# A change to a kernel

A Trainium2 kernel in raw Bass. Each change is traced through the code before it is run; then its result is given, and at the end why.

## The inputs

From the reference program:

~~~python
D_MODEL = 1024
BATCH = 1
SEQ = 512
DEPTH = 1
GRID_W = 64
CTX_LEN = 256
RET_HEADS = 8
RET_QK_DIM = 64
RET_V_DIM = 128
RET_QK_WIDTH = RET_HEADS * RET_QK_DIM
RET_V_WIDTH = RET_HEADS * RET_V_DIM
CHUNK = 128
ROPE_BASE = 10000.0
FOURIER_GROUPS = 4
FOURIER_GROUP_DIM = 128
FOURIER_WIDTH = FOURIER_GROUPS * FOURIER_GROUP_DIM
Q_OFF = 0
K_OFF = Q_OFF + RET_QK_WIDTH
V_OFF = K_OFF + RET_QK_WIDTH
G_OFF = V_OFF + RET_V_WIDTH
F_OFF = G_OFF + RET_V_WIDTH
IN_COLS = F_OFF + FOURIER_WIDTH
N_BRANCHES = 2
FFN_DIM = 2816
CONV_W = 3
N_MOD = 6
EPS = 1e-6
A_GROUPS = 8
A_WIDTH = 1024
A_GROUP_DIM = A_WIDTH // A_GROUPS
N_HEADS = 16
N_KV_HEADS = 4
HEAD_DIM = 64
B_WIDTH = N_HEADS * HEAD_DIM
KV_WIDTH = N_KV_HEADS * HEAD_DIM
WINDOW = 128
BLOCK = 128
N_EXPERTS = 16
CAPACITY_FACTOR = 2
D_EXPERT = 2048
OFF_U = 0
OFF_VA = OFF_U + A_WIDTH
OFF_Q = OFF_VA + A_WIDTH
OFF_K = OFF_Q + B_WIDTH
OFF_VB = OFF_K + KV_WIDTH
OFF_GATE = OFF_VB + KV_WIDTH
_drawn_inputs = setup_inputs
def setup_inputs(seed=0):
    out = dict(first_inputs(seed))
    for name, value in second_inputs(seed + 1).items():
        if name != "x":
            out[name + "_2"] = value
    return out
def setup_inputs(seed=0):
    import zlib
    import numpy as np
    out = dict(_drawn_inputs(seed))
    spreads = {}
    factors = {'b_mod': 4.787,
     'norm1_w': 4.223,
     'b_branch_gate': 8.0,
     'norm2_w': 3.28,
     'conv_b': 8.0,
     'ctx_2': 8.0,
     'c_ctx_2': 6.144,
     'b_ada_2': 5.752,
     'norm1_g_2': 8.0,
     'b_merge_gate_2': 8.0,
     'gmlp_ln_g_2': 8.0,
     'gmlp_ln_b_2': 8.0,
     'b_spatial_2': 8.0,
     'attn_sink_2': 8.0,
     'w_proj_b_2': 3.289,
     'norm2_g_2': 8.0}
    for name, (base, spread) in spreads.items():
        noise = np.random.default_rng([zlib.crc32(name.encode()), seed]).standard_normal(out[name].shape)
        drawn = base * np.exp(spread * noise) if base else spread * noise
        out[name] = __import__('jax').numpy.asarray(drawn.astype(out[name].dtype))
    for name, factor in factors.items():
        out[name] = (out[name] * factor).astype(out[name].dtype)
    return out
~~~

## The kernel

This version passes the check below. Parts that the changes do not touch are left out, as marked.

~~~python
from contextlib import ExitStack
import numpy as np
import concourse.bass as bass
from concourse import mybir
F32 = mybir.dt.float32
F32R = mybir.dt.float32r
ALU = mybir.AluOpType
ACT = mybir.ActivationFunctionType
AX = mybir.AxisListType
P = 128
D = 1024
KT = D // P
L = 512
# ... lines 14 to 27 left out
FG = 4
# ... lines 29 to 41 left out
CONST = {}
# ... lines 43 to 53 left out
def masked(n):
    return [(0, 0)] * (n > 0) + [(min(n, 1) + 1, 1)] * (n < TT - 1)
ACT_TURNS = 3
PE_MODS = 4
# ... lines 58 to 64 stand in the diff
    return sum(min(window(j)[4], ACT_TURNS) if by == "A" else max(window(j)[4] - ACT_TURNS, 0)
               for j in range(i))
class Banks:
    def __init__(self):
        self.tiles, self.where, self.units = [], {}, []
    def add(self, name, by, width=1):
        if width == 2 and len(self.units) % 2:
            self.units.append(None)
        i = len(self.tiles)
        assert name not in self.where, name
        nth = sum(1 for t in self.tiles if t[1] == by) + 1
        self.tiles.append((name, by, len(self.units), nth, width))
        self.where[name] = i
        self.units += [i] * width
    def skip(self, n):
        self.units += [None] * n
# ... lines 81 to 92 left out
def plan_banks():
# ... lines 94 to 104 left out
    for c in range(PE_MODS):
        b.add(("mod1", c), "A")
        b.add(("mod1", "T", c), "D")
        if c in (1, 2):
            b.skip(6)
# ... lines 110 to 115 left out
    b.skip(1)
# ... lines 117 to 137 left out
                b.add(("var", j - 1, g), "A")
    b.skip(2)
    for n in range(KT):
        b.add(("g", n), "A")
# ... lines 142 to 149 stand in the diff
    for n in range(KT):
        b.add(("out1", n), "D")
    norm("n2")
    for j in range(UPN):
# ... lines 154 to 185 left out
    b.skip(4)
    b.add(("vc2", 1), "A")
    b.skip(4)
# ... lines 189 to 204 left out
def build_two_blocks(nc, x, c, ctx, w_mod, w_in, ret_decay_f, ret_decay_b, w_ret_out, w_four_out,
# ... lines 206 to 208 left out
                     consts, rope, dft_len, dft_dim, dist, vectors, ctx_t, w_mod_rows, out):
    banks = plan_banks()
    es = ExitStack()
    with es:
# ... lines 213 to 231 left out
        ps = es.enter_context(nc.psum_tensor("ps", [P, 8 * 512], F32))
# ... lines 233 to 237 left out
        def at(off, *dims, rounded=False):
            n = int(np.prod(dims))
            assert off + n <= AW, (off, n)
            v = (arena_r if rounded else arena)[:, off:off + n]
            if len(dims) == 2:
                v = v.rearrange("p (a b) -> p a b", a=dims[0])
            if len(dims) == 3:
                v = v.rearrange("p (a b c) -> p a b c", a=dims[0], b=dims[1])
            if len(dims) == 4:
                v = v.rearrange("p (a b c d) -> p a b c d", a=dims[0], b=dims[1], c=dims[2])
            return v
        def slot(i, k):
            return slots[i % SLOTS][:, :].rearrange("p (k n) -> p k n", k=k)
        names = """landed0 landed1 landed2 landed3 landed4 landed5 landed6 landed7 chunk_free tile_full freed_a freed_d consts_in
            vecs_in half_low x_squared_odd ctx_in ctx_t_in first_mods bcast_in dve_chain pool_chain ones_ready silu_ready mods_ready high_ready low_ready
            loads_turn merged_high merged_low branch_high branch_low act_high act_low h_plain
            h_rounded h4_ready sq_ready sum_ready quarter_high final_ready root_ready ctx_squared x_squared g_quarter recip_ready scaled h_ready rope_cos rope_in q_ready kw_ready
            decay_ready qdec_ready dist_in table_in table_arg table_exp table_ready o_square g_ready
            merged_ready pair_in0 pair_in1 pair_in2 pair_in3 up_halves_in conv_mid gelu_ready act_ready ln_ready ln_stats ln_root ya_ready exp_done
# ... lines 257 to 263 stand in the diff
        def tile(name):
            w = banks.tiles[banks.where[name]][4]
            k = banks.bank(name)
            return ps[:, k * 512:k * 512 + 512 * w]
        filled = []
        def claim(pe, name):
            for by, count in banks.before(name):
                pe.wait_ge(FREED[by], count)
            return tile(name)
        def fill(name, last):
            assert banks.where[name] == len(filled), name
            filled.append(name)
            last.then_inc(S["tile_full"], 1)
        def wait_full(eng, name):
            eng.wait_ge(S["tile_full"], banks.where[name] + 1)
            return tile(name)
        evacuated = {"A": 0, "D": 0}
        def free(name, by, last):
            _, b, _, nth, _ = banks.tiles[banks.where[name]]
            evacuated[by] += 1
            assert b == by and nth == evacuated[by], name
            if last is None:
                nc.vector.sem_inc(FREED[by], 1)
            else:
                last.then_inc(FREED[by], 1)
        def wait_freed(eng, name):
            _, by, _, nth, _ = banks.tiles[banks.where[name]]
            eng.wait_ge(FREED[by], nth)
# ... lines 292 to 398 left out
        def wait_spent(sp, n):
            if order[n] in ROW_MODS:
                sp.wait_ge(S["mod_summed"], summed_mods(*order[n]))
            elif order[n] in last_tile:
                sp.wait_ge(S["tile_full"], banks.where[last_tile[order[n]]] + 1)
# ... lines 404 to 409 left out
        branches = {"m1": ((11264, FG), (0, KT)), "m2": ((0, KT), (4096, KT))}
# ... lines 411 to 415 left out
        SUM_TO = {2: 6, 3: 4, 4: 6, 6: 6}
# ... lines 417 to 460 left out
        rinvs = [[at(13440 + 512 * (2 * j + g), L) for g in range(2)] for j in range(2)]
        rinvs += [rinvs[0], [at(17792, L), at(10880, L)]]
        band = at(18304, P)
# ... lines 464 to 473 stand in the diff
        def branch_high(tag, p, k):
            return first_highs[tag][:, k, :] if p == 0 and k < 4 else (h_high, h_low)[p][:, k, :]
        act_highs = [at(14336, 4, L, rounded=True), h_high, h_low, at(11264, 2, L, rounded=True)]
# ... lines 477 to 552 left out
        def _(sp):
# ... lines 554 to 583 left out
            sp.wait_ge(S["tile_full"], banks.where["m2", "proj", "b", 1, 3] + 1)
# ... lines 585 to 595 left out
            for j in range(STEPS):
                for r in range(2):
                    if (j, r) == (STEPS - 1, 1):
                        continue
                    if r == 0:
                        sp.wait_ge(S["half_free"], 2 * j + 2)
# ... lines 602 to 619 left out
            for t in range(TT - 1):
                sp.wait_ge(S["out_ready"], 2 * t + 2)
                sp.dma_start(out[0, t * P:(t + 1) * P, :], out_sb[:, t, :]).then_inc(S["stored"], 16)
            for hh in range(2):
                sp.wait_ge(S["out_ready"], 2 * TT - 1 + hh)
                sp.dma_start(out[0, L - P:L, hh * 512:(hh + 1) * 512],
                             out_sb[:, TT - 1, hh * 512:(hh + 1) * 512]).then_inc(S["stored"], 16)
            sp.wait_ge(S["stored"], 16 * (TT + 1))
        @block.tensor
        def _(pe):
# ... lines 630 to 681 left out
            def norm_step(m, tag, width, k):
                first = SUM_TO.get(m, 0)
# ... lines 684 to 706 left out
            def mod_turn(tag, c):
# ... lines 708 to 712 left out
                fill((tag, "T", c), last)
            def mod_step(tag, c):
                w = slot(landed(pe, (tag, c)), KT)
                t = claim(pe, (tag, c))
# ... lines 717 to 720 left out
                fill((tag, c), last)
            def merge(tag):
                ready = 0 if tag == "m1" else FG + KT
                for i, (kind, part, nq) in enumerate(MERGE):
                    name = (tag, kind, part, nq)
                    tiles = [(*name, n) for n in range(4)]
                    if kind == "gate":
                        done = 3 if (tag, i) == ("m2", 0) else 0
                        feature_tiles(name, tiles[done:], h_parts, c0=done * P)
# ... lines 730 to 739 left out
            def route_bias_tile():
                pe.wait_ge(S["router_in"], 16)
                t = claim(pe, "rbias")
# ... lines 743 to 745 left out
                fill("rbias", last)
            def route_step(k):
                if k == 0:
                    pe.wait_ge(S["router_w"], 1)
                r = claim(pe, "router") if k == 0 else tile("router")
# ... lines 751 to 754 left out
                if k == KT - 1:
                    fill("router", last)
            def out_proj(tag, mtag, m, norm_tag):
# ... lines 758 to 762 left out
                for n in range(4, KT):
                    feature_tiles((tag, 1), [(tag, n)], x, c0=n % 4 * P,
# ... lines 765 to 786 left out
            def context_state():
                pe.wait_ge(S["kw_ready"], 4)
                wait_freed(pe, ("vc", 1, CT - 1))
                t = claim(pe, "S").rearrange("p (d j e) -> p d j e", d=2, j=4)
# ... lines 791 to 796 left out
                fill("S", last)
            def half_states():
                wait_freed(pe, ("v", 1, TT - 1))
                wait_freed(pe, ("kt", TT - 1))
                t = claim(pe, "KV").rearrange("p (d j e) -> p d j e", d=2, j=4)
# ... lines 802 to 807 left out
                fill("KV", last)
# ... lines 809 to 817 left out
            def scores(j, c):
                for g in range(2):
                    claim(pe, ("s", j, c, g))
                for i in range(2 * c, 2 * c + 2):
                    for g in range(2):
# ... lines 823 to 826 left out
                        if i % 2:
                            fill(("s", j, c, g), last)
            def weighted(j, g, start):
                t = claim(pe, ("o", j, g)) if start else tile(("o", j, g))
# ... lines 831 to 835 left out
                if not start:
                    fill(("o", j, g), last)
            def carried(j):
# ... lines 839 to 841 left out
                claim(pe, ("o", j, 1))
                for d in range(2):
                    for c in range(2):
                        src = state if c == d else half_state
                        for g in (1, 0):
# ... lines 847 to 850 left out
                            if g == 0 and d + c == 2:
                                fill(("o", j, 0), last)
            def variance(j):
                for g in range(2):
                    wait_freed(pe, ("o", j, g))
                    t = claim(pe, ("var", j, g))
                    fill(("var", j, g), pe.matmul(t, mean_ones[:, 0:P], osqs[g], start=True, stop=True))
# ... lines 858 to 868 left out
                if j:
                    variance(j - 1)
            for n in range(2):
                feature_tiles(("in1", 4 + n), [("g", 4 * n + i) for i in range(4)], h_parts)
# ... lines 873 to 891 stand in the diff
            first_tiles(("up", 0), [("up", 0, n) for n in range(4)], h_parts, "h_ready", 2 * KT)
            for j in range(1, UPN):
                feature_tiles(("up", j), [("up", j, n) for n in range(4)], h_parts)
            for j in range(6):
                kt = 4 if j < 5 else 2
                w = parts_of(("down", j), kt)
                for n in range(KT):
                    t = tile(("down", n)) if j else claim(pe, ("down", n))
# ... lines 900 to 905 left out
                    if j == 5:
                        fill(("down", n), last)
# ... lines 908 to 918 left out
            for i in range(2):
                feature_tiles(("in2", 1), [("u", 4 + i)], h_parts, c0=i * P)
            norm(4, "nf1", L, lambda: feature_tiles(("in2", 1), [("u", 6)], h_parts, c0=2 * P), 6)
            feature_tiles(("in2", 1), [("u", 7)], h_parts, c0=3 * P)
# ... lines 923 to 925 left out
            pe.wait_ge(S["stage2_in"], 16 * 4)
# ... lines 927 to 930 left out
            for cc in range(TT):
                pe.wait_ge(S["ln_ready"], cc + 1)
                for g in range(NG):
                    t = claim(pe, ("mix", g)) if cc == 0 else tile(("mix", g))
                    last = pe.matmul(t[:, cc * P:(cc + 1) * P], va[:, cc, g * P:(g + 1) * P], ws_t[:, g, :],
                                     start=True, stop=True)
                    if cc == TT - 1:
                        fill(("mix", g), last)
            feature_tiles(("in2", 4), [("q2", i) for i in range(1, 4)], h_parts, c0=P)
            feature_tiles(("in2", 5), [("q2", 4 + i) for i in range(4)], h_parts)
            feature_tiles(("in2", 6), [("k2", i) for i in range(2)], h_parts)
            token_tiles(("in2", 6), [("vb", t) for t in range(TT)], h_parts, c0=256, width=256)
            pe.wait_ge(S["h_ready"], 5 * KT)
            feature_tiles(("in2", 6), [("kc2", 1)], hc2_parts, width=LC, c0=P)
            feature_tiles(("in2", 6), [("kc2", 0)], hc2_parts, width=LC)
            token_tiles(("in2", 6), [("vc2", 0)], hc2_parts, c0=256, width=256)
# ... lines 947 to 1015 left out
            def first_gate(n):
                name = ("m2", *MERGE[0])
                feature_tiles(name, [(*name, n)], h_parts, c0=n * P)
# ... lines 1019 to 1022 left out
            for i in range(UNITS + 2):
# ... lines 1024 to 1039 left out
                if i == 0:
                    token_tiles(("in2", 6), [("vc2", 1)], hc2_parts, c0=256, width=256, t0=1)
# ... lines 1042 to 1074 left out
            pe.wait_ge(S["chosen_ready"], 1)
# ... lines 1076 to 1096 left out
            def gather(it, steps=range(STEPS)):
                pe.wait_ge(S["sel_ready"], it + 1)
                for j in steps:
                    for r in range(2):
# ... lines 1101 to 1107 left out
                        elif it == 0 and d == 1:
                            last.then_inc(S["xe_first"], 1)
            def widen(it, j, first, full):
                if it == 0 and first == 0 and j == 0:
                    pe.wait_ge(S["xe_first_kept"], 1)
# ... lines 1113 to 1118 left out
                for r in range(2):
# ... lines 1120 to 1133 left out
                    if it == 0 and first == 0 and r == 0:
                        la.then_inc(S["half_free"], 1)
                        lb.then_inc(S["half_free"], 1)
# ... lines 1137 to 1147 left out
            def weigh(it):
                b0 = weighed_at(it)
                pe.wait_ge(S["hmt_ready"], FQ * it + (FQ if b0 else 2))
                if it == 0:
                    pe.wait_ge(S["rank_masked"], 1)
# ... lines 1153 to 1165 left out
            def spread_rows(it):
                pe.wait_ge(S["x_added"], KT * it)
                for i, src in enumerate((mod_cols2[:, 40:48, 0], cols[:, 3, V1["final"]:V1["final"] + KT])):
# ... lines 1169 to 1171 left out
                    last.then_inc(S["rows_full"], 1)
# ... lines 1173 to 1180 left out
            for it in range(PAIRS):
# ... lines 1182 to 1191 left out
                if it == PAIRS - 1:
                    pe.wait_ge(S["rows_kept"], 4)
# ... lines 1194 to 1233 left out
        def _(act_e):
            A = act_e.activation
            def copy_out(name, dst, func=ACT.Copy, width=512, **kw_):
                t = wait_full(act_e, name)[:, 0:width]
                free(name, "A", A(dst, t, func, **kw_))
# ... lines 1239 to 1279 left out
            def round_h(nth, k, high, src):
                act_e.wait_ge(S["h_plain"], KT * {0: 0, 1: 1, 4: 2}[nth] + k + 1)
                A(high(k, 0, src.shape[2]), src[:, k, :], ACT.Copy).then_inc(S["h_rounded"], 1)
            issued = [0]
            def prepare(name):
                for i in next_splits(issued, name):
# ... lines 1286 to 1291 left out
                    A(slots_r[high_slot(i)][:, 0:n], slots[sl][:, 0:n], ACT.Copy).then_inc(S["high_ready"], 1)
# ... lines 1293 to 1296 left out
            def half_high(kind, i, q):
# ... lines 1298 to 1302 left out
                A(slots_r[high_slot(at_split)][:, c], slots[split[at_split] % RAW][:, c], ACT.Copy).then_inc(
# ... lines 1304 to 1313 left out
            def mod_rows(tag, c):
                if c >= 2:
                    wait_full(act_e, (tag, "T", c - 2))
                copy_out((tag, c), m_sb[:, c % 2, :])
            def rope_raw(tag, i, g, rawbuf, scale):
# ... lines 1319 to 1321 left out
                copy_out((tag, i), rawbuf[i] if g < 8 else rawbuf[:, i % 2, :], ACT.Copy, scale=scale)
            def branch_highs(tag, p, ks):
                for k in ks:
                    A(branch_high(tag, p, k), branch_views[tag][p][:, k, :], ACT.Copy).then_inc(
                        S["branch_high"], 1)
            def merge_gates(tag, vi):
                for i, (kind, part, nq) in enumerate(MERGE):
# ... lines 1329 to 1331 left out
                    if kind == "gate":
                        first = 8 if (tag == "m1") == (part == "a") else 0
                        for n in range(4):
                            if i == 3 and n == 1:
                                if tag == "m1":
                                    wait_freed(act_e, ("z", FG - 1))
# ... lines 1338 to 1341 left out
                            col = V1["b_gate"] + first + 4 * nq + n
                            copy_out((tag, "gate", part, nq, n), merge_views[tag]["ab".index(part)][:, 4 * nq + n, :],
# ... lines 1344 to 1346 left out
                    if i == 4:
                        if tag == "m1":
                            act_e.wait_ge(S["g_ready"], KT)
# ... lines 1350 to 1352 left out
                    if i == 7:
                        wait_full(act_e, (tag, "proj", "a", 1, 3))
                        for k in range(KT):
                            act_e.wait_ge(S["merged_ready"], (0 if tag == "m1" else KT) + k + 1)
                            A(h_high[:, k, :], merge_views[tag][0][:, k, :], ACT.Copy).then_inc(S["merged_high"], 1)
# ... lines 1358 to 1363 left out
            for k in range(0, KT, 2):
# ... lines 1365 to 1368 left out
                copy_out(("xT", k), xT[:, k, :])
# ... lines 1370 to 1390 left out
            A(ea, decay, ACT.Exp).then_inc(S["decay_exp"], 1)
            act_e.wait_ge(S["decay_ready"], 1)
            for d in range(2):
                for t in range(CT):
                    c0 = CONST["age"][0] + 2 * d + t
                    A(ctxw[:, d, t, :], lg[:, 8 * d:8 * d + 8], ACT.Exp, scale=cst[:, c0:c0 + 1]).then_inc(
                        S["decay_exp"], 1)
# ... lines 1398 to 1402 left out
            for t in range(CT):
                copy_out(("kc", t), kc[:, t, :])
# ... lines 1405 to 1411 left out
            def decay_table(h):
                if h >= 4:
                    wait_freed(act_e, ("s", h // 2 - 2, 1, h % 2))
                tb, c0, c1 = tables[h // 2 % 2][h % 2], P, 2 * P
                A(tb[:, 0:c0], dist_sb[:, 0:c0], ACT.Exp, scale=ea[:, 8 + h:9 + h])
                A(tb[:, c1:], dist_sb[:, c1:], ACT.Exp, scale=lg[:, h:h + 1])
                act_e.wait_ge(S["table_arg"], h + 1)
                A(tb[:, c0:c1], tb[:, c0:c1], ACT.Exp).then_inc(S["table_exp"], 1)
            def g_high(q):
# ... lines 1421 to 1426 left out
                A(slots_r[high_slot(g_split)][:, c], slots[split[g_split] % RAW][:, c], ACT.Copy).then_inc(
                    S["g_quarter"], 1)
            def keep_head(j, g):
# ... lines 1430 to 1433 left out
                free(("o", j, g), "A", A(obuf[:, 2 * j + g, :], t, ACT.Copy))
            act_e.wait_ge(S["dist_in"], 32)
# ... lines 1436 to 1439 left out
            A(carry[:, 1, :], qcol[:, 1, :], ACT.Exp, scale=-float(HALF)).then_inc(S["decay_exp"], 1)
# ... lines 1441 to 1443 left out
            for j in range(H1 // 2 + 1):
# ... lines 1445 to 1459 left out
                for g in range(2):
                    if j == 3:
                        act_e.wait_ge(S["o_square"], g + 1)
                    copy_out(("var", j - 1, g), rinvs[j - 1][g], ACT.Sqrt, bias=eps_col)
# ... lines 1464 to 1468 left out
            for n in range(KT):
                if n == 4:
                    prepare(("in1", 5))
                copy_out(("g", n), at(10240 + 512 * n, L), ACT.Silu)
            mod_load("mod1", 5)
            prepare(("in1", 6))
# ... lines 1475 to 1485 stand in the diff
                if k == 0:
                    mod_load("mod1", 11)
                if k == 3:
# ... lines 1489 to 1499 left out
            def round_act(k):
                act_e.wait_ge(S["act_ready"], k + 1 if k < FT - 2 else FT)
                A(act_high(k), act[:, k, :], ACT.Copy).then_inc(S["act_high"], 1)
# ... lines 1503 to 1524 left out
            def first_high(q):
# ... lines 1526 to 1529 left out
                A(slots_r[high_slot(first_in2)][:, c], slots[split[first_in2] % RAW][:, c], ACT.Copy).then_inc(
# ... lines 1531 to 1546 left out
            for k in range(0, KT // 2, 2):
                copy_out(("cT2", k), hc2[:, 2 * k:2 * k + 2, :].rearrange("p a b -> p (a b)"))
# ... lines 1549 to 1553 left out
            for n in range(KT):
# ... lines 1555 to 1561 left out
                copy_out(("u", n), ug[:, n, :], ACT.Gelu_apprx_tanh)
            norm_affine(5, hc2, LC, lambda k: scale_a[:, 1, k:k + 1], lambda k: mod_cols2[:, k, 1:2])
            for hh in range(2):
                prepare(("in2", 2 + hh))
                for t in range(TT):
                    copy_out(("va", hh, t), va[:, t, hh * 512:(hh + 1) * 512], ACT.Gelu_apprx_tanh)
# ... lines 1568 to 1570 left out
            for i in range(2):
                copy_out(("ws", i), ws_t[:, 4 * i:4 * i + 4, :].rearrange("p a b -> p (a b)"))
# ... lines 1573 to 1584 left out
            for t in range(TT):
                copy_out(("vb", t), vb[:, t, :], width=256)
            act_e.wait_ge(S["kdup_ready"], 1)
            t = wait_full(act_e, ("kc2", 0))
            for kv in range(2):
                for o in (0, 64):
                    last = A(kcdup[o:o + 64, kv, :], t[64 * kv:64 * kv + 64, 0:LC], ACT.Copy)
            free(("kc2", 0), "A", last)
            copy_out(("vc2", 0), vcx[:, 0, :], width=256)
# ... lines 1594 to 1613 left out
            def att_keep(i, u):
                act_e.wait_ge(S["at_full"], sum(window(x)[4] for x in range(i)) + u + 1)
                A(prob_ts[i % 2][:, 512 * u:512 * u + 512], ps[:, turn_bank(i, u) * 512:(turn_bank(i, u) + 1) * 512],
                  ACT.Copy).then_inc(S["at_kept_a"], 1)
            def gate_high(q):
# ... lines 1619 to 1623 left out
                last = A(slots_r[high_slot(gate_split)][:, c], slots[split[gate_split] % RAW][:, c], ACT.Copy)
# ... lines 1625 to 1627 left out
            for i in range(UNITS + 1):
# ... lines 1629 to 1631 left out
                if i < UNITS:
                    att_exp(i, 0)
                    if i == 0:
                        copy_out(("vc2", 1), vcx[:, 1, :], width=256)
# ... lines 1636 to 1646 left out
            def keep_tokens(t, hh):
                copy_out(("ht", t, hh), h2_tok[:, t, 512 * hh:512 * hh + 512], scale=recip[:, t:t + 1])
# ... lines 1649 to 1652 left out
            act_e.wait_ge(S["aff_read"], 1)
            free("affT", "A", A(aff_t[0:NE, :], wait_full(act_e, "affT")[0:NE, :], ACT.Copy))
# ... lines 1655 to 1660 left out
            def keep_gathered(it):
                for d in range(4):
                    if it == 0 and d == 0:
                        act_e.wait_ge(S["xe_first"], 1)
# ... lines 1665 to 1669 left out
                    if it == 0 and d == 1:
                        last.then_inc(S["xe_first_kept"], 1)
                last.then_inc(S["xe_low"], 1)
            keep_gathered(0)
            for it in range(PAIRS):
                free_before = LOOP_FREE + it * PAIR_CHUNKS
                if it == PAIRS - 1:
                    for i, dst in enumerate((g2_row, final_row)):
                        act_e.wait_ge(S["rows_full"], i + 1)
                        for hh in range(2):
                            A(dst[:, hh * 512:(hh + 1) * 512], ps[:, (4 + 2 * i + hh) * 512:(5 + 2 * i + hh) * 512],
                              ACT.Copy).then_inc(S["rows_kept"], 1)
# ... lines 1682 to 1688 left out
                for n in range(FQ):
                    act_e.wait_ge(S["hmt_full"], FQ * it + n + 1)
                    A(hmid_t[:, 4 * n:4 * n + 4, :].rearrange("p a b -> p (a b)"),
                      ps[:, (turned_at(it) + n) * 512:(turned_at(it) + n + 1) * 512], ACT.Copy).then_inc(
                          S["hmt_ready"], 1)
                if it + 1 < PAIRS:
                    keep_gathered(it + 1)
                    act_e.wait_ge(S["chunk_free"], free_before + PAIR_CHUNKS)
                    for hh in range(2):
                        A(y_sb[:, hh * 512:(hh + 1) * 512], ps[:, (4 + hh) * 512:(5 + hh) * 512],
                          ACT.Copy).then_inc(S["y_ready"], 1)
# ... lines 1700 to 1709 left out
        def _(ve):
# ... lines 1711 to 1718 left out
            def prepare(name):
                for i in next_splits(issued, name):
                    sl, n = split[i] % RAW, split_words(i)
                    ve.wait_ge(S["high_ready"], i + 1)
                    ve.tensor_tensor(slots_r[sl][:, 0:n], slots[sl][:, 0:n],
                                     slots_r[high_slot(i)][:, 0:n].bitcast(F32), ALU.subtract).then_inc(
# ... lines 1725 to 1735 left out
            def low_h(nth, k, high, low, src, shift=None):
                ve.wait_ge(S["h_rounded"], KT * nth + k + 1)
                if shift is not None:
                    ve.scalar_tensor_tensor(low(k, 0, L), src[:, k, :], shift(k), high(k, 0, L).bitcast(F32),
                                            ALU.add, ALU.subtract).then_inc(S["h_ready"], 1)
                    return
                ve.tensor_tensor(low(k, 0, src.shape[2]), src[:, k, :], high(k, 0, src.shape[2]).bitcast(F32),
                                 ALU.subtract).then_inc(S["h_ready"], 1)
            both_rows = [("mod2", c) for c in range(4)]
            def mod_sum(tag, c):
# ... lines 1746 to 1756 left out
                last.then_inc(S["mod_summed"], 1)
            def mod_columns(tag, c):
                cc, vi = (mod_cols, 0) if tag == "mod1" else (mod_cols2, 3)
                b = cols[:, vi, V1["b_mod"] + 4 * c:V1["b_mod"] + 4 * c + 4]
                if (tag, c) in ROW_MODS:
                    ve.wait_ge(S["mod_summed"], summed_mods(tag, c))
# ... lines 1763 to 1828 left out
                free(name, "D", ve.tensor_tensor(dst.rearrange("p (h e) -> p h e", e=DV), t,
                                                 wide(negmean[:, 4:8].unsqueeze(2), P, 4, DV), ALU.add))
            def merged_rest(tag, k):
                ve.wait_ge(S["merged_high"], (0 if tag == "m1" else KT) + k + 1)
                ve.tensor_tensor(merged_low[tag][:, k, :], merge_views[tag][0][:, k, :],
                                 h_high[:, k, :].bitcast(F32), ALU.subtract).then_inc(S["merged_low"], 1)
            def branch_rest(tag, p):
                done = (0 if tag == "m1" else FG + KT) + (branches[tag][0][1] if p else 0)
                for k in range(branches[tag][p][1]):
                    ve.wait_ge(S["branch_high"], done + k + 1)
                    ve.tensor_tensor(branch_lows[tag][p][:, k, :], branch_views[tag][p][:, k, :],
                                     branch_high(tag, p, k).bitcast(F32), ALU.subtract).then_inc(
# ... lines 1841 to 1859 left out
                        free(name, "D", ve.tensor_tensor(v, t, v, ALU.mult))
# ... lines 1861 to 1870 left out
                    free(name, "D", ve.scalar_tensor_tensor(xT[:, n, :], t, cc[:, gate + n, 0:1], xT[:, n, :],
                                                            ALU.mult, ALU.add))
            def projected(tag, cc):
# ... lines 1874 to 1890 left out
                free("rbias", "D", ve.tensor_copy(route_bias, wait_full(ve, "rbias")[:, 0:NE]))
# ... lines 1892 to 1896 left out
            for k in range(1, KT, 2):
# ... lines 1898 to 1901 left out
                free(("xT", k), "D", ve.tensor_copy(xT[:, k, :], wait_full(ve, ("xT", k))))
            norm_recip(0, "n1", L)
            norm_scale(0, "n1", xT, hT, L)
            def first_low(q):
# ... lines 1906 to 1908 left out
                return ve.tensor_tensor(slots_r[sl][:, c], slots[sl][:, c],
                                        slots_r[high_slot(0)][:, c].bitcast(F32), ALU.subtract)
# ... lines 1911 to 1930 left out
            ve.wait_ge(S["decay_exp"], 1)
# ... lines 1932 to 1943 left out
            ve.wait_ge(S["decay_exp"], 5)
# ... lines 1945 to 1953 left out
            for hh in range(2):
# ... lines 1955 to 1958 left out
                for t in range(TT):
                    centred(("v", hh, t), v1[:, t, hh * 512:(hh + 1) * 512])
                    if (hh, t) == (1, 1):
                        ss = wait_full(ve, "S")
                        free("S", "D", ve.tensor_copy(state[:, :, :, :].rearrange("p d j e -> p (d j e)"), ss))
                        for tt in range(TT):
                            kk = wait_full(ve, ("kt", tt)).rearrange("p (h e) -> p h e", e=DK)
                            free(("kt", tt), "D", ve.tensor_tensor(
# ... lines 1967 to 1973 left out
            def decayed(j, c):
                for g in range(2):
# ... lines 1976 to 1982 left out
                    free(("s", j, c, g), "D", last)
            def carry_states():
                ve.wait_ge(S["decay_exp"], 6)
# ... lines 1986 to 1991 left out
                free("KV", "D", last)
# ... lines 1993 to 2000 left out
            for i, q in enumerate((2, 3, 0, 1)):
                ve.wait_ge(S["g_quarter"], i + 1)
                c = slice(q * SLOT // 4, (q + 1) * SLOT // 4)
                last = ve.tensor_tensor(slots_r[sl][:, c], slots[sl][:, c],
                                        slots_r[high_slot(g_split)][:, c].bitcast(F32), ALU.subtract)
# ... lines 2006 to 2013 left out
            for n in range(KT):
# ... lines 2015 to 2017 left out
                ve.tensor_tensor(obuf[:, n, :], at(10240 + 512 * n, L), obuf[:, n, :], ALU.mult).then_inc(
                    S["g_ready"], 1)
                if n == 4:
                    mod_sum("mod1", 4)
            for t in range(2):
                wait_freed(ve, ("f", t))
                b = wait_full(ve, ("f", t + 2))
                last = ve.tensor_tensor(f_tok[:, 2 + t, :], f_tok[:, t, :], b, ALU.subtract)
                if t:
                    last.then_inc(S["f_ready"], 1)
                free(("f", t + 2), "D", ve.tensor_tensor(f_sums[:, t, :], f_tok[:, t, :], b, ALU.add))
            wait_freed(ve, ("f", TT - 1))
            ve.tensor_tensor(f_tok[:, 0, :], f_sums[:, 0, :], f_sums[:, 1, :], ALU.add)
            ve.tensor_tensor(f_tok[:, 1, :], f_sums[:, 0, :], f_sums[:, 1, :], ALU.subtract).then_inc(
                S["f_ready"], 1)
            mod_sum("mod1", 5)
            prepare(("in1", 6))
            mod_columns("mod1", 4)
# ... lines 2036 to 2044 stand in the diff
            ve.wait_ge(S["mods_ready"], 1)
            norm_scale(2, "n2", xT, hT, L, lambda k: scale_a[:, 2, k:k + 1],
                       split_h=(2, *h_parts, lambda k: mod_cols[:, 24 + k, 0:1]))
# ... lines 2048 to 2050 left out
            def act_rest(k0):
                for k in range(k0, min(k0 + 4, FT)):
                    ve.wait_ge(S["act_high"], k + 1)
                    ve.tensor_tensor(act_low_v[:, k, :], act[:, k, :], act_high(k).bitcast(F32),
                                     ALU.subtract).then_inc(S["act_low"], 1)
            mod_sum("mod2", UP_MODS[0])
            for j in range(UPN):
                for n in range(4):
# ... lines 2059 to 2063 left out
                    free(("up", j, n), "D", ve.scalar_tensor_tensor(
# ... lines 2065 to 2087 left out
            for n in range(KT):
                residual([("down", n)], 40, mod_cols, n)
                for q in {0: (0,), KT - 1: (1, 2, 3)}.get(n, ()):
# ... lines 2091 to 2093 left out
                    last = ve.tensor_tensor(slots_r[sl][:, c], slots[sl][:, c],
                                            slots_r[high_slot(first_in2)][:, c].bitcast(F32), ALU.subtract)
# ... lines 2096 to 2099 left out
            def context(k):
                free(("cT2", k), "D", ve.tensor_copy(hc2[:, 2 * k:2 * k + 2, :].rearrange("p a b -> p (a b)"),
# ... lines 2102 to 2119 left out
            ve.wait_ge(S["stage2_in"], 16 * 4)
# ... lines 2121 to 2134 left out
            for g in range(NG):
# ... lines 2136 to 2138 left out
                free(("mix", g), "D", ve.tensor_tensor(
# ... lines 2140 to 2194 left out
            def gate_low(q):
# ... lines 2196 to 2198 left out
                last = ve.tensor_tensor(slots_r[sl][:, c], slots[sl][:, c],
                                        slots_r[high_slot(gate_split)][:, c].bitcast(F32), ALU.subtract)
# ... lines 2201 to 2235 left out
            free("router", "D", ve.tensor_tensor(aff, r, wide(recip[:, 0:TT].unsqueeze(2), P, TT, NE), ALU.mult))
# ... lines 2237 to 2239 left out
            ve.tensor_tensor(aff, aff, wide(top.unsqueeze(2), P, TT, NE), ALU.subtract).then_inc(
# ... lines 2241 to 2247 left out
            for i in range(CAP // 8):
# ... lines 2249 to 2251 left out
                if i == 0:
                    ins.then_inc(S["aff_read"], 1)
                    ve.wait_ge(S["aff_read"], 1)
# ... lines 2255 to 2258 left out
            ve.tensor_tensor(chosen[0:NE, :], rt_work[0:NE, :], aff_t[0:NE, :], ALU.not_equal).then_inc(
                S["chosen_ready"], 1)
            ve.wait_ge(S["chosen_ready"], 1)
# ... lines 2262 to 2264 left out
            free("slotT", "D", ve.tensor_tensor(slot_of[:, :, :].rearrange("p a b -> p (a b)"),
# ... lines 2266 to 2299 left out
            ve.tensor_tensor(rank[0:NE, :], rank[0:NE, :], chosen[0:NE, :], ALU.mult).then_inc(S["rank_masked"], 1)
# ... lines 2301 to 2325 left out
            ve.wait_ge(S["rows_kept"], 4)
# ... lines 2327 to 2338 left out
        def _(po):
# ... lines 2340 to 2344 left out
            def rope_cosines(tag, i, g, cs, rawbuf, rcosbuf):
# ... lines 2346 to 2349 left out
                po.tensor_tensor(rcosbuf[:, i % 2, :], plain, cs[:, 0, :], ALU.mult).then_inc(
# ... lines 2351 to 2357 left out
            po.dma_start(dist_sb, dist[:, 0:3 * P]).then_inc(S["dist_in"], 16)
            po.dma_start(tpos, dist[:, 3 * P:3 * P + HALF]).then_inc(S["dist_in"], 16)
            po.wait_ge(S["dist_in"], 32)
            po.wait_ge(S["decay_ready"], 2)
            wait_full(po, ("v", 0, TT - 1))
            def table_argument(h):
                if h >= 4:
                    wait_freed(po, ("s", h // 2 - 2, 1, h % 2))
                c0, c1 = P, 2 * P
                tb, d = tables[h // 2 % 2][h % 2][:, c0:c1], dist_sb[:, c0:c1]
# ... lines 2368 to 2390 left out
                    table_diagonal(h)
                if j != 1:
                    decay_queries(max(j - 1, 0))
            decay_queries(H1 // 2 - 1)
# ... lines 2395 to 2401 stand in the diff
                    po.wait_ge(S["sq_ready"], KT * NTH_SQUARES[m] + k + 1)
                    if k > 1:
                        po.wait_ge(S["sum_ready"], SUMMED[m] + k - 1)
                    po.tensor_tensor(squares(m, k), squares(m, k), squares(m, k - 1),
# ... lines 2406 to 2426 left out
            po.dma_start(ln_rows[:, 0, :], gmlp_ln_g_2[0].partition_broadcast(P)).then_inc(S["stage2_in"], 16)
            po.dma_start(ln_rows[:, 1, :], gmlp_ln_b_2[0].partition_broadcast(P)).then_inc(S["stage2_in"], 16)
            po.dma_start(bs_rows[:, :, :], b_spatial_2[0].partition_broadcast(P)).then_inc(S["stage2_in"], 16)
            po.dma_start(ws_raw[:, :, :], w_spatial_2[0].rearrange("g p q -> p g q")).then_inc(
                S["stage2_in"], 16)
# ... lines 2432 to 2447 left out
def rope_table(angles, signs):
    return np.stack([np.cos(angles), signs[:, None] * np.sin(angles)], 1)
def shape_constants():
    f = np.float32
    c = np.zeros((P, NCONST), f)
# ... lines 2453 to 2455 left out
    p, n = np.arange(P)[:, None], np.arange(P)[None, :]
    put("ident", p == n)
    mask = np.zeros((P, 2, P), f)
    mask[:, 0] = np.where(n >= p, 0.0, -1e30)
    mask[:, 1] = np.where(n <= p, 0.0, -1e30)
    put("mask", mask.reshape(P, 2 * P))
    put("iota", np.arange(CAP)[None, :] + 1)
    put("slotcol", np.arange(P)[:, None] % CAP + 1)
    put("age", np.concatenate([LC - 1 - p, LC - 1 - P - p, p, P + p], 1))
    sel = np.zeros((P, 2), f)
# ... lines 2466 to 2469 left out
    t = np.arange(L)
    row, col = (t // 64).astype(f), (t % 64).astype(f)
    inv = (f(10000.0) ** (-np.arange(16, dtype=f) / f(16))).astype(f)
    a1 = np.concatenate([row[None] * inv[:, None], col[None] * inv[:, None]], 0)
    a1 = np.tile(a1, (4, 1)).astype(np.float64)
    r1 = rope_table(a1, np.where(np.arange(P) % 64 < 32, 1.0, -1.0)).astype(f)
# ... lines 2476 to 2483 stand in the diff
    return dict(consts=c, rope=r1,
                dft_len=np.ascontiguousarray(dl).astype(f),
                dft_dim=dd.astype(f), dist=dist.astype(f))
_INS = ["x", "c", "ctx", "c_ctx", "w_mod", "b_mod", "norm1_w", "w_in", "ret_decay_f", "ret_decay_b",
# ... lines 2488 to 2492 left out
def rows_of_outputs(w):
    return np.ascontiguousarray(w[0].T.reshape(12, 4, P, D).swapaxes(1, 2))
# ... lines 2495 to 2499 left out
def steps_of_pairs(w):
    rows = w.shape[2] // STEPS // P
    w = w.reshape(PAIRS, 2, STEPS, P, rows, w.shape[3])
    return np.ascontiguousarray(w.transpose(0, 2, 3, 4, 1, 5)).reshape(PAIRS, STEPS, P, 2 * SLOT)
def columns_of(v):
    return v.reshape(-1, P).T
def vector_columns(w):
    cols = np.zeros((P, 4, P), np.float32)
    first = dict(c=w["c"], c_ctx=w["c_ctx"], norm1=w["norm1_w"], norm2=w["norm2_w"], final=w["final_norm_w"],
# ... lines 2509 to 2512 left out
    for i, rows, at in ((0, first, V1), (1, dict(w0=conv[0], w1=conv[1]), V2),
# ... lines 2514 to 2518 left out
def rows_by_partition(a):
    return np.ascontiguousarray(a.reshape(-1, P, a.shape[-1]).swapaxes(0, 1))
def chunks_of_columns(w):
    w = w.reshape(w.shape[0] // P, P, w.shape[1] // 512, 512)
    return np.ascontiguousarray(w.transpose(2, 1, 0, 3))
VECTORS = ["c_ctx", "b_mod", "norm1_w", "b_branch_gate", "norm2_w", "conv_w", "conv_b", "final_norm_w",
           "b_ada_2", "norm1_g_2", "b_merge_gate_2", "norm2_g_2", "final_g_2"]
def kernel(**inputs):
# ... lines 2527 to 2530 left out
    tensors = {n: np.ascontiguousarray(inputs[n]) for n in _INS} | shape_constants()
# ... lines 2532 to 2536 left out
    first = tensors["w_mod"][0, :, 0:512 * PE_MODS].reshape(D, 2, PE_MODS, 256).swapaxes(1, 2)
    tensors["w_mod"] = chunks_of_columns(first.reshape(D, 512 * PE_MODS))
# ... lines 2539 to 2554 left out
~~~

## The check

Each version is built for the chip and then run in the instruction-level simulator with its race detector on. The run must end, and the outputs must be finite and agree with the reference within bounds. A version can fail by a data race, a semaphore race, a deadlock, NaN or inf, wrong values, a read of memory that it has not written, or a refusal by the build. The simulator fills memory that was never written with NaN and refuses most reads of bytes that still belong to an earlier tile.

## Change 1, to the kernel above

~~~diff
--- before.py
+++ after.py
@@ -58,7 +58,8 @@
 ROW_MODS = ([("mod1", c) for c in range(PE_MODS, 12)]
             + [("mod2", c) for c in (4, 5, 0, 6, 1, 7, 2, 8, 3, 9, 10, 11)])
 UP_MODS = [c for tag, c in ROW_MODS if tag == "mod2"]
-FA_PARTS = ((2, 256, 256), (3, 512, 256), (0, 0, 128), (1, 128, 128))
+FA_PARTS = ((2, 256, 128, 1, 2), (3, 512, 128, 1, 2), (0, 0, 64, 0, 4), (1, 128, 64, 2, 4))
+NYQ = L // 2
 def turn_bank(i, u):
     return 6 + (u + (window(i)[4] == 4)) % 2
 def turns_before(i, by):
@@ -142,8 +143,8 @@
     for t in range(TT):
         b.add(("f", t), "AD"[t // 2])
     for g in range(FG):
-        for m in range(2):
-            b.add(("fa", g, m), "A")
+        b.add(("fa", g), "A")
+    b.skip(4)
     for g in range(FG):
         b.add(("z", g), "D")
     merge("m1")
@@ -257,7 +258,7 @@
             kdup_ready as_half as_full nm_ready sink_arg sink_exp at_full at_kept_a at_kept_d
             r_ready pv_full pv_free row_ready aff_exp router_in router_w aff_ready rank_ready sel_ready wsel_full
             wsel_ready xe_full xe_low xe_high gate_full up_full silu_done hm_ready hmt_full hmt_ready y_ready sc_full x_added
-            f_ready stored decay_exp stage2_in mod_summed half_free xe_first xe_first_kept aff_read chosen_ready rank_masked last0 last1 last2 last3 late0 late1 late2 rows_full rows_kept
+            f_ready sine_kept stored decay_exp stage2_in mod_summed half_free xe_first xe_first_kept aff_read chosen_ready rank_masked last0 last1 last2 last3 late0 late1 late2 rows_full rows_kept
             yg_ready tok_full tok_squared tok_root tok_recip out_ready rows_in mod_landed0 mod_landed1 mod_landed2""".split()
         S = {n: es.enter_context(nc.semaphore(n)) for n in names}
         FREED = {"A": S["freed_a"], "D": S["freed_d"]}
@@ -464,10 +465,11 @@
         g_split = split.index(chunk_at["in1", 4])
         f_tok = at(5120, TT, 512)
         f_sums = at(11264, 2, 512)
-        fa = at(7168, FG, 2, L)
+        fa = at(7168, FG, L)
+        sine_part = at(9216, FG, NYQ)
         z = at(11264, FG, L)
         dftd = at(13312, 2, P)
-        dft_cols = at(14336, 2, 768)
+        dft_cols = at(14336, 768)
         act = at(0, FT, L)
         act_low_v = at(0, FT, L, rounded=True)
         first_highs = {"m1": at(9216, 4, L, rounded=True), "m2": at(16384, 4, L, rounded=True)}
@@ -873,19 +875,18 @@
             token_tiles(("in1", 6), [("f", t) for t in range(TT)], h_parts)
             pe.wait_ge(S["dist_in"], 64)
             for g in range(FG):
-                for m in range(2):
-                    t = claim(pe, ("fa", g, m))
-                    for k, c0, n in FA_PARTS:
-                        pe.wait_ge(S["f_ready"], 1 if k >= 2 else 2)
-                        o = c0 if k < 2 else 256
-                        last = pe.matmul(t[:, o:o + n], f_tok[:, k, g * P:(g + 1) * P], dft_cols[:, m, c0:c0 + n],
-                                         start=(k != 3), stop=(k != 2))
-                    fill(("fa", g, m), last)
+                t = claim(pe, ("fa", g)).rearrange("p (m k) -> p m k", m=2)
+                for k, c0, n, first, step in FA_PARTS:
+                    pe.wait_ge(S["f_ready"], 1 if k >= 2 else 2)
+                    last = pe.matmul(t[:, :, first:NYQ:step], f_tok[:, k, g * P:(g + 1) * P],
+                                     dft_cols[:, c0:c0 + 2 * n].rearrange("p (m n) -> p m n", m=2),
+                                     start=(k != 3), stop=(k != 2))
+                fill(("fa", g), last)
             for g in range(FG):
                 t = claim(pe, ("z", g))
-                wait_freed(pe, ("fa", g, 1))
-                pe.matmul(t, dftd[:, 0, :], fa[:, g, 0, :], start=True, stop=False)
-                fill(("z", g), pe.matmul(t, dftd[:, 1, :], fa[:, g, 1, :], start=False, stop=True))
+                wait_freed(pe, ("fa", g))
+                pe.matmul(t[:, NYQ + 1:L], dftd[:, 1, :], fa[:, g, NYQ + 1:L], start=True, stop=True)
+                fill(("z", g), pe.matmul(t[:, 0:NYQ + 1], dftd[:, 0, :], fa[:, g, 0:NYQ + 1], start=True, stop=True))
             merge("m1")
             out_proj("out1", "m1", 2, "n2")
             norm(2, "n2", L, k0=6)
@@ -1475,11 +1476,12 @@
             for t in range(2):
                 copy_out(("f", t), f_tok[:, t, :])
             mod_load("mod1", 6)
+            act_e.wait_ge(S["g_ready"], 8)
             for g in range(FG):
-                for m in range(2):
-                    if g == 0 and m == 0:
-                        act_e.wait_ge(S["g_ready"], 8)
-                    copy_out(("fa", g, m), fa[:, g, m, :])
+                copy_out(("fa", g), fa[:, g, :])
+            for g in range(FG):
+                A(sine_part[:, g, 1:NYQ], wait_full(act_e, ("z", g))[:, NYQ + 1:L], ACT.Copy).then_inc(
+                    S["sine_kept"], 1)
             merge_gates("m1", 0)
             prepare(("out1", 0))
             def between_out1(k):
@@ -2036,9 +2038,11 @@
             mod_columns("mod1", 5)
             for g in range(FG):
                 t = wait_full(ve, ("z", g))
-                ve.tensor_copy(z[:, g, :].rearrange("p (r four) -> p four r", four=4)[:, 0:4:2, :],
-                               t[:, 0:256].rearrange("p (j r) -> p j r", j=2))
-                free(("z", g), "D", ve.tensor_copy(z[:, g, 1:L:2], t[:, 256:512]))
+                ve.wait_ge(S["sine_kept"], g + 1)
+                ve.tensor_copy(z[:, g, 0:NYQ + 1:NYQ], t[:, 0:NYQ + 1:NYQ])
+                ve.tensor_tensor(z[:, g, 1:NYQ], t[:, 1:NYQ], sine_part[:, g, 1:NYQ], ALU.add)
+                free(("z", g), "D", ve.tensor_tensor(z[:, g, L - 1:NYQ:-1], t[:, 1:NYQ], sine_part[:, g, 1:NYQ],
+                                                     ALU.subtract))
             merged_tiles("m1")
             projected("out1", mod_cols)
             norm_recip(2, "n2", L)
@@ -2395,7 +2399,7 @@
             wait_full(po, ("o", H1 // 2 - 1, 1))
             po.dma_start(silu_row[:, 0, :], c[0].partition_broadcast(P)).then_inc(S["rows_in"], 16)
             po.wait_ge(S["g_ready"], KT)
-            po.dma_start(dft_cols[:, :, :], dft_len).then_inc(S["dist_in"], 16)
+            po.dma_start(dft_cols[:, :], dft_len).then_inc(S["dist_in"], 16)
             po.dma_start(dftd[:, :, :], dft_dim).then_inc(S["dist_in"], 16)
             def sum_squares(m):
                 for k in range(1, SUM_TO[m] + 1):
@@ -2476,8 +2480,10 @@
     k = np.arange(L)
     w = 2 * np.pi * ((k[:, None] * k[None, :]) % L) / L
     s = 1.0 / np.sqrt(L * 128.0)
-    dl = np.stack([np.cos(w), np.sin(w)], 1) * s
-    dl = np.concatenate([dl[0:P, :, 0::4], dl[0:P, :, 2::4], dl[0:P, :, 1::2], dl[P:2 * P, :, 1::2]], 2)
+    cs, sn = np.cos(w) * s, np.sin(w) * s
+    lone = np.concatenate([cs[0:P, L // 2:L // 2 + 1], sn[0:P, 4:L // 2:4]], 1)
+    dl = np.concatenate([cs[0:P, 0:L // 2:4], lone, cs[0:P, 2:L // 2:4], sn[0:P, 2:L // 2:4]]
+                        + [v[o:o + P, 1:L // 2:2] for o in (0, P) for v in (cs, sn)], 1)
     wd = 2 * np.pi * ((p * n) % P) / P
     dd = np.stack([np.cos(wd), -np.sin(wd)], 1)
     dist = np.concatenate([np.arange(3 * P)[None, :] - P - p, np.tile(np.arange(1, HALF + 1), (P, 1))], 1)
~~~

### Trace

1. The diff, in order.
- `FA_PARTS` gains five fields per row, and `NYQ = 256`.
- `plan_banks`: eight `("fa", g, m)` tiles become four `("fa", g)` tiles plus `b.skip(4)`.
- A new semaphore, `sine_kept`.
- Arena: `fa` is 7168..9216, `sine_part` is 9216..10240, and `dft_cols` is 14336..15104.
- TensorE: four matmuls per group go into one bank with a (m, k) view, and `z` becomes two separate matmuls.
- ScalarE: four `fa` copies, then four copies of z columns 257..511 into `sine_part`.
- VectorE: `z` is built from a two-column copy, an add and a reversed subtract.
- Pool: the DMA of `dft_cols` becomes 2-D.
- Host: a new column order for `dft_len`.

2. Host columns. The pieces have widths cos 0::4 = 64, lone = 1 + 63 = 64, cos 2::4 = 64 and sin 2::4 = 64. Then come cos odd and sin odd for rows 0..127 (256 columns), and the same for rows 128..255 (256 columns). The total is 768, which equals `at(14336, 768)`. The list sum sits inside `np.concatenate(..., 1)`, so the axis is 1. The new local names `cs`, `sn` and `lone` replace nothing that the printed function uses.

3. Do the parts index these columns rightly?
- Row (2, 256, 128, 1, 2) takes columns 256..511 as m=0 cos and m=1 sin, written to `t[:, :, 1:256:2]`, 128 each.
- Row (3, 512, 128, 1, 2) takes 512..767 to the same outputs.
- Row (0, 0, 64, 0, 4) takes 0..127 to k = 0, 4, ..., 252.
- Row (1, 128, 64, 2, 4) takes 128..255 to k = 2, 6, ..., 254.

The outputs cover 256 + 128 + 128 = 512 words, so the whole tile is written before the copy. Shapes match on both sides as [128, 2, n].

4. Do the start flags destroy partial sums? k=2 starts and clears the bank's bits, and k=3 adds to the odd columns. k=0 then starts, which clears bits but not data (the Trainium skill's PSUM page), and overwrites only its own columns. k=1 does the same. No later matmul adds to the odd columns, so their sums stand.

5. The folding. `f_tok` 2 and 3 hold x[t] − x[t+256] for odd frequencies, with rows 0..127 and 128..255. `f_tok` 0 is the sum of all four blocks, valid for k mod 4 = 0. `f_tok` 1 is s0 − s1, for k mod 4 = 2. Frequency 256 is 0 mod 4, so the lone cosine column belongs to `f_tok` 0, and it lands at m=1, k=0, which is tile word 256. Hence `fa` words 0..256 are cosines 0..256 and 257..511 are sines 1..255.

6. The z matmuls. The first writes words 257..511 (255 columns) with −sin, and the second writes 0..256 (257 columns) with cos. Both start. The second's clear leaves the first's data in place, and neither range accumulates. VectorE forms z[k] = C + S for k = 1..255. The reversed slice `L - 1:NYQ:-1` is 511..257, 255 elements, receiving t[k] − S[k] at 512 − k. Sine is odd and cosine even, so that is right. Words 0 and 256 take C alone through `0:257:256`, where the sine term is zero. The five writes cover all 512 words of `z`, and `sine_part` word 0 is never read.

7. Operand legality. Each VectorE `tensor_tensor` has one PSUM and one SBUF input, within the one-PSUM-input rule. The reversed output has step −1, which the Trainium skill lists among VectorE steps; whether the slicing accepts it rests on the builder. The TensorE outputs are F32 and fit one bank. The arena views are unrounded on both matmul sides.

8. Bank order. Let f begin at unit U. Before, fa held U+4..U+11 and z U+12..U+15. Now fa holds U+4..U+7, the skip U+8..U+11, and z U+12..U+15, so later banks and parity are unchanged. z(g) shares fa(g)'s bank, and `wait_freed(pe, ("fa", g))` precedes its matmuls. The first merge tiles, from U+16, have empty units eight back, and f tiles sixteen back. `before` is left out, but PE has already waited for `f_ready` 2. VectorE raised that after `wait_freed` of ("f", 0..3 as needed) and its own f reads, so those banks are ordered even if `before` returns nothing. Counts nth and `where` are computed from the plan, and the four fa fills and frees follow it in order.

9. Can ScalarE and VectorE collide on a z bank? ScalarE waits for z(g) full, reads, and increments `sine_kept` on that instruction. VectorE waits `sine_kept >= g + 1` before its first read: 1 for g=0, 3 for g=2, 4 for g=3. Only ScalarE increments it, in order. `free` rides on VectorE's last z read, after ScalarE's read. No overlap remains.

10. A cycle? PE does fa 0..3, and ScalarE copies all four with no wait on z. PE then does z 0..3, needing only those frees. ScalarE keeps the sines, and VectorE follows. VectorE's preceding `prepare(("in1", 6))` pairs with ScalarE work issued before the fa copies. No wait points backwards. The `g_ready` 8 wait stays ahead of the first fa write.

11. Who else touches 9216..10240? The old `fa` covered it under the same `g_ready` wait, and the new writes come later still, so earlier users are closed. Later, `first_highs["m1"]` is at 9216, so k=0 overwrites sine groups 0 and 1. Previously only PE read there; now VectorE does. Is ScalarE's rounding ordered after VectorE's read? In `merge_gates`, `wait_freed(act_e, ("z", FG - 1))` stands at i=3, n=1, and that free is on VectorE's final subtract. Gates copied earlier go to `merge_views`, whose offsets are left out. Those views must live alongside `first_highs` from 9216, so nothing printed puts them on `sine_part`.

12. Other aliases. `z` at 11264 covers `f_sums` and old gate outputs. VectorE reads both by the subtract that raises `f_ready` to 2, PE waits for that before its z matmuls, and VectorE waits for z full before writing z. `dftd` is unchanged and `dft_cols` shrinks; PE still waits `dist_in` 64. `fa` at 7168 is overwritten only after PE's z reads, as with the old lower half.

13. Weighing. The algebra, coverage, semaphores and bank plan all close. The riskiest access is VectorE's read of `sine_part` under the later `first_highs` write, closed by `wait_freed(act_e, ("z", FG - 1))`. What remains open is the unseen view offsets and the builder's handling of the negative slice. The forecast is a pass.

Verdict before the run: it passes the check (chance of passing: 85 in 100).

### Result

The version passed the check.

## Why change 1 passed

A near version failed with a data race:

~~~text
PsumBankConflict: PSUM bank conflict (core 0): Activation READ(ps) and the earlier PE WRITE(ps) both use PSUM bank 2, partitions 0-31, and nothing orders them: the earlier instruction is PE instruction #4488 and engine Activation is only synchronized with PE instructions through #4484.
Prior Instruction I-5352 :  PE Matmult out=[dt.float32@ps_set+1024:[[4096, 128], [1, 256]]] in=[dt.float32@arena_set+1189888:[[18432, 64], [1, 256]], dt.float32@arena_set+1183872:[[18432, 64], [1, 128]]] start_tensor_calc=True stop_tensor_calc=True tile_size=(64, 128) tile_position=(64, 0)  update:S[as_full]++1
[cut]
~~~

From that version to this one:

~~~diff
--- before.py
+++ after.py
@@ -145,4 +145,5 @@
     for g in range(FG):
         b.add(("fa", g), "A")
+    b.skip(4)
     for g in range(FG):
         b.add(("z", g), "D")
~~~

The easiest place to break was the bank plan. Eight `("fa", g, m)` tiles became four `("fa", g)` tiles, and `b.skip(4)` keeps the total at eight units, so `z` and every later planned tile keep their old banks.

This matters because attention also uses banks outside the plan. `turn_bank` returns fixed bank 6 or 7, and `att_keep` indexes `ps` with it. The near version lacks only the skip, so everything from `z` on moves four units, or four banks modulo eight.

Its message names a PE write `ps_set+1024` that updates `as_full`. 1024 / 512 is bank 2, which is not one of the two that `turn_bank` returns; the lines that choose this write's bank are left out. ScalarE's read of bank 2 has synchronized with PE only through #4484, while the write is #4488. The PSUM page says a TensorE write and a ScalarE read on one bank and quadrant must be ordered.

The reading tile is not named. It is likely a planned tile copied around the start of attention, such as `("vc2", 1)`, whose copy follows `att_exp(i, 0)` at `i == 0`. With the skip every later planned tile returns to its old bank, and the check reports no conflict. The rule comes from the message and the page; the eight-unit count comes from the code.

The trace in hindsight. The deciding step is 8: it counts eight units and keeps later banks unchanged. It never ties this to attention's fixed banks, and step 13 ranks `sine_part` riskiest instead.

Step 1 is false: "gains five fields per row"; each row goes from three fields to five, a gain of two. Step 6 is false where it says "The five writes cover all 512 words of `z`": per group VectorE makes three writes, a copy of 2 words, an add of 255 and a subtract of 255, which do cover the 512.

Steps 11 and 12 rest partly on left-out lines: the `merge_views` offsets, and what later overwrites `fa`. Step 11's "must live alongside" is a guess. Step 8 leaves `before` unseen.

The pass settles, for the simulator, the reversed slice, the view offsets and the absence of a cycle. It settles nothing about the chip.

To carry over. When a change removes tiles from a rotating PSUM bank plan, recount the units modulo eight and check later planned tiles against code that uses fixed banks outside the plan, such as `turn_bank`.
